# A change to a kernel

A Trainium2 kernel in Tile. Each change is traced through the code before it is run; then its result is given, and at the end why.

## The inputs

From the reference program:

~~~python
D_MODEL = 2048
BATCH = 1
SEQ = 256
DEPTH = 1
Q_BLOCK = 128
ROPE_THETA = 10000.0
NORM_EPS = 1e-6
MLA_HEADS = 8
MLA_NOPE_DIM = 128
MLA_ROPE_DIM = 64
MLA_V_DIM = 128
MLA_Q_LORA = 512
MLA_KV_LORA = 256
MLA_OUT = MLA_HEADS * MLA_V_DIM
DIFF_HEADS = 4
DIFF_HEAD_DIM = 128
DIFF_V_DIM = 2 * DIFF_HEAD_DIM
DIFF_W = DIFF_HEADS * 2 * DIFF_HEAD_DIM
DIFF_OUT = DIFF_HEADS * DIFF_V_DIM
MIX_WIDTH = MLA_OUT + DIFF_OUT
IN_SPLITS = (MLA_Q_LORA, MLA_KV_LORA, MLA_ROPE_DIM, DIFF_W, DIFF_W, DIFF_W)
IN_WIDTH = sum(IN_SPLITS)
MEM_TOKENS = 256
X_HEADS = 4
X_HEAD_DIM = 128
X_WIDTH = X_HEADS * X_HEAD_DIM
FFN_HIDDEN = int(math.ceil(8 * D_MODEL / 3 / 256) * 256)
kernel_name = "hybrid_mla_diffattn_parallel_heads_encoder"
_drawn_inputs = setup_inputs
def setup_inputs(seed: int = 0) -> dict:
    key = jax.random.key(seed)
    ks = iter(jax.random.split(key, 40))
    def dense(shape):
        return jax.random.normal(next(ks), shape, jnp.float32) * (shape[-2] ** -0.5)
    def gain(n):
        return 1.0 + 0.02 * jax.random.normal(next(ks), (DEPTH, n), jnp.float32)
    x = jax.random.normal(next(ks), (BATCH, SEQ, D_MODEL), jnp.float32)
    mem = jax.random.normal(next(ks), (BATCH, MEM_TOKENS, D_MODEL), jnp.float32)
    offsets = jax.random.randint(next(ks), (BATCH, 1), 0, 1024, dtype=jnp.int32)
    positions = jnp.arange(SEQ, dtype=jnp.int32)[None, :] + offsets
    return {
        "x": x,
        "mem": mem,
        "positions": positions,
        "g_mix": gain(D_MODEL),
        "w_in": dense((DEPTH, D_MODEL, IN_WIDTH)),
        "g_q_lat": gain(MLA_Q_LORA),
        "w_uq": dense((DEPTH, MLA_Q_LORA, MLA_HEADS * (MLA_NOPE_DIM + MLA_ROPE_DIM))),
        "g_kv_lat": gain(MLA_KV_LORA),
        "w_ukv": dense((DEPTH, MLA_KV_LORA, MLA_HEADS * (MLA_NOPE_DIM + MLA_V_DIM))),
        "lambda_q1": 0.1 * jax.random.normal(next(ks), (DEPTH, DIFF_HEAD_DIM), jnp.float32),
        "lambda_k1": 0.1 * jax.random.normal(next(ks), (DEPTH, DIFF_HEAD_DIM), jnp.float32),
        "lambda_q2": 0.1 * jax.random.normal(next(ks), (DEPTH, DIFF_HEAD_DIM), jnp.float32),
        "lambda_k2": 0.1 * jax.random.normal(next(ks), (DEPTH, DIFF_HEAD_DIM), jnp.float32),
        "g_diff_sub": gain(DIFF_V_DIM),
        "w_out": dense((DEPTH, MIX_WIDTH, D_MODEL)),
        "g_xattn": gain(D_MODEL),
        "g_mem": gain(D_MODEL),
        "w_xq": dense((DEPTH, D_MODEL, X_WIDTH)),
        "w_xk": dense((DEPTH, D_MODEL, X_WIDTH)),
        "w_xv": dense((DEPTH, D_MODEL, X_WIDTH)),
        "w_xo": dense((DEPTH, X_WIDTH, D_MODEL)),
        "g_ffn": gain(D_MODEL),
        "w_gate": dense((DEPTH, D_MODEL, FFN_HIDDEN)),
        "w_up": dense((DEPTH, D_MODEL, FFN_HIDDEN)),
        "w_down": dense((DEPTH, FFN_HIDDEN, D_MODEL)),
        "g_final": 1.0 + 0.02 * jax.random.normal(next(ks), (D_MODEL,), jnp.float32),
    }
def setup_inputs(seed=0):
    import zlib
    import numpy as np
    out = dict(_drawn_inputs(seed))
    spreads = {}
    factors = {'g_mix': 2.87,
     'g_q_lat': 8.0,
     'g_kv_lat': 8.0,
     'lambda_q1': 2.891,
     'g_diff_sub': 4.916,
     'g_xattn': 8.0,
     'g_mem': 8.0,
     'g_ffn': 4.186,
     'g_final': 2.716}
    for name, (base, spread) in spreads.items():
        noise = np.random.default_rng([zlib.crc32(name.encode()), seed]).standard_normal(out[name].shape)
        drawn = base * np.exp(spread * noise) if base else spread * noise
        out[name] = __import__('jax').numpy.asarray(drawn.astype(out[name].dtype))
    for name, factor in factors.items():
        out[name] = (out[name] * factor).astype(out[name].dtype)
    return out
~~~

## The kernel

This version passes the check below. Parts that the changes do not touch are left out, as marked.

~~~python
import math
from contextlib import ExitStack
import numpy as np
import concourse.bass as bass
import concourse.tile as tile
from concourse import mybir
from concourse.masks import make_identity
from concourse._compat import with_exitstack
F32 = mybir.dt.float32
F32R = mybir.dt.float32r
BF16 = mybir.dt.bfloat16
I32 = mybir.dt.int32
AF = mybir.ActivationFunctionType
ALU = mybir.AluOpType
AX = mybir.AxisListType
P = 128
S = 256
NT = S // P
D = 2048
KT = D // P
NH = 8
DN = 128
DR = 64
QL = 512
KVL = 256
DH = 4
DD = 128
DV = 256
XH = 4
XD = 128
FF = 5632
NFC = FF // 512
NPC = (FF - 512) // 1024
GU_KINDS = "PPWPWPPP"
DN_KINDS = "PP" + "PPPW" * NPC
PLAIN, SUMS = ((0, 0), (0, 1), (1, 0), (1, 1)), ((0, 1), (0, 0), (1, 1), (1, 0))
EPS = 1e-6
LAMBDA_INIT = 0.8 - 0.6 * math.exp(-0.3 * 0)
RMAGIC = 12582912.0
class Split:
    def __init__(self, h, l):
        self.h, self.l = h, l
    def __getitem__(self, idx):
        return Split(self.h[idx], self.l[idx])
def turn_constants(n=5):
    from fractions import Fraction
    pi = Fraction(314159265358979323846264338327950288419716939937510582097494459, 10**62)
    left = 1 / (2 * pi)
    parts = []
    for _ in range(n):
        e = math.floor(math.log2(abs(float(left))))
        q = Fraction(2) ** (e - 11)
        v = round(left / q) * q
        parts.append(float(v))
        left -= v
    return parts
@with_exitstack
def encoder_block(ctx: ExitStack, tc: tile.TileContext, a, out):
    nc = tc.nc
    PS = bass.MemoryType.PSUM
    const = ctx.enter_context(tc.tile_pool(name="const", bufs=1))
    wp = ctx.enter_context(tc.tile_pool(name="wp", bufs=3))
    act = ctx.enter_context(tc.tile_pool(name="act", bufs=24))
    sb = ctx.enter_context(tc.tile_pool(name="sb", bufs=2))
    small = ctx.enter_context(tc.tile_pool(name="small", bufs=4))
    pacc = ctx.enter_context(tc.tile_pool(name="pacc", bufs=4, space=PS))
    pps = ctx.enter_context(tc.tile_pool(name="pps", bufs=4, space=PS))
    tables = ExitStack()
    tp = tables.enter_context(tc.tile_pool(name="tp", bufs=1))
    def mm(o, l, r, start, stop):
        nc.tensor.matmul(o, l.h, r.h, start=start, stop=False)
        nc.tensor.matmul(o, l.h, r.l, start=False, stop=False)
        nc.tensor.matmul(o, l.l, r.h, start=False, stop=stop)
    last_split, last_cast = [None], [None]
    def split_into(dst, src, scale=None):
        if scale is None:
            last_cast[0] = nc.scalar.copy(out=dst.h, in_=src).ins
            last_split[0] = nc.vector.tensor_tensor(out=dst.l, in0=src, in1=dst.h.bitcast(F32), op=ALU.subtract).ins
        else:
            nc.scalar.activation(dst.h, src, AF.Copy, scale=scale)
            nc.vector.scalar_tensor_tensor(
                out=dst.l, in0=src, scalar=scale, in1=dst.h.bitcast(F32), op0=ALU.mult, op1=ALU.subtract
            )
    def act_tile(shape=(P, 4, S), name="act"):
        return Split(
            act.tile(list(shape), F32R, name=name + "_h", tag="act"),
            act.tile(list(shape), F32R, name=name + "_l", tag="act"),
        )
    def weights(src, fine=False, pool=None, before_k=None, cut=None, raw=None):
        nk, ncols = src.shape[1:]
        begun = raw is not None
        if not begun:
            raw = wp.tile([P, 2048], F32, name="wraw", tag="wraw", bufs=3)
        raw = raw[:, :nk * ncols].rearrange("p (k c) -> p k c", k=nk)
        step = 1 if fine else nk
        for k in range(0, nk, step):
            if before_k is not None:
                before_k(k)
            if begun and k == 0:
                continue
            tc.keep_in_program_order(nc.sync.dma_start(out=raw[:, k:k + step, :], in_=src[:, k:k + step, :]))
        ks = []
        step = max(1, 1024 // ncols // 2 * 2)
        for k in range(0, nk, step):
            n = min(step, nk - k)
            if pool:
                w = pool((P, n, ncols), "w")
            else:
                w = [wp.tile([P, 1024], F32R, name=x, tag=x, bufs=4)[:, :n * ncols].rearrange("p (k c) -> p k c", k=n)
                     for x in ("wh", "wl")]
                w = Split(*w)
            if fine:
                for j in range(n):
                    for c in ([slice(0, ncols)] if cut is None or k + j else [slice(0, cut), slice(cut, ncols)]):
                        split_into(w[:, j, c], raw[:, k + j, c])
            else:
                split_into(w, raw[:, k:k + n, :])
            ks += [w[:, j, :] for j in range(n)]
        return ks
    def project(actT, pieces, before=None, fine=0):
        accs = [pacc.tile([P, 512], F32, name="acc", tag="acc") for _ in range(NT)]
        ncols = pieces[0].shape[2]
        nk = sum(src.shape[1] for src in pieces)
        kt = 0
        for i, src in enumerate(pieces):
            if before is not None:
                before(i)
            for w in weights(src, i < fine):
                x = actT(kt)
                for tt in range(NT):
                    mm(accs[tt][:, :ncols], x[tt] if isinstance(x, tuple) else x[:, tt * P:(tt + 1) * P], w,
                       start=kt == 0, stop=kt == nk - 1)
                kt += 1
        return accs
    def nat(name):
        return sb.tile([P, 512], F32, name=name, tag="nat", bufs=7)
    def ps_tile(name):
        return pps.tile([P, 512], F32, name=name, tag="ps")
    def rstd_of(ms, eps, name):
        cols = ms.shape[-1]
        r = small.tile([P, cols], F32, name=name, tag=name, bufs=2)
        nc.vector.tensor_scalar(out=r, in0=ms, scalar1=eps, scalar2=None, op0=ALU.add)
        nc.gpsimd.tensor_tensor(out=r, in0=r, in1=mhalf[:, :cols], op=ALU.pow)
        return r
    def meansq(src, dst, cols, n):
        junk = sb.tile([P, 512], BF16, name="junk", tag="junk", bufs=1)
        nc.scalar.activation(junk[:, :cols], src, AF.Square, scale=n ** -0.5, accum_out=dst)
    LAT = KVL + DR
    lat_raw = wp.tile([P, 2048], F32, name="wraw", tag="wraw", bufs=3)
    for c0, c1 in ((0, QL), (QL, QL + LAT)):
        tc.keep_in_program_order(nc.scalar.dma_start(out=lat_raw[:, c0:c1], in_=a["w_in_lat"][0, :, 0, c0:c1]))
    warm = nat("warm")[:, :256]
    nc.vector.memset(warm, 0.0)
    first = small.tile([P, 1], F32, name="first", bufs=1)
    nc.scalar.copy(out=first, in_=warm[:, :1])
    warm = warm.bitcast(BF16)
    wps = pps.tile([P, 512], F32, name="wps", tag="ps")
    for _ in range(8):
        nc.tensor.matmul(wps, warm[:, :P], warm, start=True, stop=True)
    gains = const.tile([P, 74], F32, name="gains")
    g_mix, g_q, g_kv = gains[:, 0:16], gains[:, 16:20], gains[:, 20:22]
    g_x, g_m, g_f = gains[:, 22:38], gains[:, 38:54], gains[:, 54:70]
    NF = DR // 2 + DD // 2
    posi = const.tile([P, NT], I32, name="posi")
    invf = const.tile([P, NF], F32, name="invf")
    ident = const.tile([P, P], F32, name="ident")
    make_identity(nc, ident)
    mhalf = const.tile([P, 8], F32, name="mhalf")
    nc.gpsimd.memset(mhalf, -0.5)
    class Transposed:
        def __init__(self, src, g, name, first=None):
            self.src, self.g, self.name, self.pieces, self.first = src, g, name, [], first
        def load(self, i, k=0, n=4):
            if k == 0:
                self.pieces.append(act_tile(name=self.name))
            t = self.pieces[i]
            raw = act.tile([P, 4, S], F32, name="xraw", tag="act")
            tc.keep_in_program_order(nc.sync.dma_start(out=raw[:, :n, :], in_=self.src[i, :, k:k + n, :]))
            if i == k == 0 and self.first is not None:
                self.first()
            for j in range(n):
                kt = 4 * i + k + j
                split_into(t[:, k + j, :], raw[:, j, :], self.g[:, kt:kt + 1])
        def load_one(self, k):
            self.load(0, k, 1)
        def __call__(self, kt):
            return self.pieces[kt // 4][:, kt % 4, :]
    x_res = [const.tile([P, D], F32, name=f"xres{tt}") for tt in range(NT)]
    xss = small.tile([P, NT, 4], F32, name="xss", tag="xss", bufs=1)
    x0T = Transposed(a["xT"], g_mix, "x0T",
                     lambda: tc.keep_in_program_order(nc.sync.dma_start(out=gains, in_=a["gains"])))
    w_in = a["w_in"]
    acc_q = [pacc.tile([P, 512], F32, name="acc", tag="acc") for _ in range(NT)]
    acc_kv = [ps_tile("acckv") for _ in range(NT)]
    for i in range(8):
        if i == 1:
            x0T.load(0, 2, 2)
        elif i and i % 2 == 0:
            x0T.load(i // 2)
        if i == 3:
            tc.keep_in_program_order(nc.sync.dma_start(out=posi, in_=a["pos"]))
            tc.keep_in_program_order(nc.sync.dma_start(out=invf, in_=a["invf"].partition_broadcast(P)))
        if i >= 6:
            tc.keep_in_program_order(
                nc.sync.dma_start(out=x_res[i - 6], in_=a["x"][(i - 6) * P:(i - 5) * P, :]))
        for k, w in enumerate(weights(a["w_in_lat"][i], i == 0, before_k=x0T.load_one if i == 0 else None,
                                      cut=QL if i == 0 else None, raw=lat_raw if i == 0 else None)):
            xk = x0T(2 * i + k)
            for tt in range(NT):
                x = xk[:, tt * P:(tt + 1) * P]
                mm(acc_q[tt], x, w[:, :QL], i + k == 0, i == 7 and k == 1)
                mm(acc_kv[tt][:, :LAT], x, w[:, QL:], i + k == 0, i == 7 and k == 1)
    posf = const.tile([P, NT], F32, name="posf")
    nc.gpsimd.tensor_copy(out=posf, in_=posi)
    ang = tp.tile([P, NT, NF], F32, name="ang")
    for tt in range(NT):
        nc.gpsimd.tensor_scalar(out=ang[:, tt, :], in0=invf, scalar1=posf[:, tt:tt + 1], scalar2=None, op0=ALU.mult)
    a1r = tp.tile([P, NT, NF], F32R, name="a1r")
    nc.gpsimd.tensor_copy(out=a1r, in_=ang)
    a1 = a1r.bitcast(F32)
    a2 = tp.tile([P, NT, NF], F32, name="a2")
    nc.gpsimd.tensor_tensor(out=a2, in0=ang, in1=a1, op=ALU.subtract)
    turns = tp.tile([P, NT, NF], F32, name="turns")
    prod = tp.tile([P, NT, NF], F32, name="prod")
    def less_whole(dst, src):
        nc.gpsimd.tensor_scalar(out=ang, in0=src, scalar1=RMAGIC, scalar2=-RMAGIC, op0=ALU.add, op1=ALU.add)
        nc.gpsimd.tensor_tensor(out=dst, in0=src, in1=ang, op=ALU.subtract)
    cs = turn_constants()
    terms = [(a1, cs[4]), (a2, cs[3]), (a1, cs[3]), (a2, cs[2]), (a1, cs[2]), (a2, cs[1]), (a1, cs[1]), (a2, cs[0]),
             (a1, cs[0])]
    for n, (part, c) in enumerate(terms):
        dst = turns if n == 0 else prod
        nc.gpsimd.tensor_scalar(out=dst, in0=part, scalar1=c, scalar2=None, op0=ALU.mult)
        if n >= 4:
            less_whole(prod, prod)
        if n:
            nc.gpsimd.tensor_tensor(out=turns, in0=turns, in1=prod, op=ALU.add)
    less_whole(turns, turns)
    nc.gpsimd.tensor_scalar(out=prod, in0=turns, scalar1=0.25, scalar2=None, op0=ALU.add)
    less_whole(prod, prod)
    def rope(dst, src, c_t, s_t, heads, half):
        n = heads * 2 * half
        sv = src.rearrange("p (g t f) -> p g t f", g=heads, t=2)
        dv = dst.rearrange("p (g t f) -> p g t f", g=heads, t=2)
        tmp = nat("ropetmp")
        tv = tmp[:, :n].rearrange("p (g t f) -> p g t f", g=heads, t=2)
        for h in range(2):
            nc.vector.tensor_tensor(out=tv[:, :, h, :], in0=sv[:, :, 1 - h, :],
                                    in1=s_t[:, h, :].unsqueeze(1).to_broadcast([P, heads, half]), op=ALU.mult)
            nc.vector.tensor_tensor(out=dv[:, :, h, :], in0=sv[:, :, h, :],
                                    in1=c_t[:, h, :].unsqueeze(1).to_broadcast([P, heads, half]), op=ALU.mult)
        nc.vector.tensor_tensor(out=dst, in0=dst, in1=tmp[:, :n], op=ALU.add)
    def transposed(dst, src, tt, n, gain=None, raw=None):
        pt = ps_tile("pt")
        for j in range(n):
            nc.tensor.transpose(out=pt[:, j * P:(j + 1) * P], in_=src[:, j * P:(j + 1) * P], identity=ident)
        pv = pt[:, :n * P].rearrange("p (j t) -> p j t", t=P)
        if gain is not None:
            g = nat("gT").rearrange("p (j t) -> p j t", t=P) if raw is None else raw[:, :, tt * P:(tt + 1) * P]
            nc.vector.tensor_tensor(out=g[:, :n, :], in0=pv, in1=gain.unsqueeze(2).to_broadcast([P, n, P]),
                                    op=ALU.mult)
            pv = g[:, :n, :]
        split_into(dst[:, :n, tt * P:(tt + 1) * P], pv)
    def rms_rows(c, src, tt, width, n, name):
        nc.vector.tensor_scalar(out=c[:, :width], in0=src[:, :width], scalar1=rstd1[:, tt:tt + 1], scalar2=None,
                                op0=ALU.mult)
        ss = small.tile([P, 1], F32, name="ss", tag="ss")
        meansq(c[:, :n], ss, n, n)
        r = rstd_of(ss, EPS, name)
        nc.vector.tensor_scalar(out=c[:, :n], in0=c[:, :n], scalar1=r, scalar2=None, op0=ALU.mult)
    def diff_project(half, which):
        return project(x0T, [w_in[2 * which + half, i] for i in range(4)])
# ... lines 273 to 275 left out
    for tt in range(NT):
        for c in range(4):
            meansq(x_res[tt][:, c * 512:(c + 1) * 512], xss[:, tt, c:c + 1], 512, D)
    xs1 = small.tile([P, NT], F32, name="xs1", tag="xs1", bufs=1)
    nc.vector.reduce_sum(out=xs1, in_=xss, axis=AX.X)
    rstd1 = rstd_of(xs1, EPS, "rstd1")
    two_pi = float(np.nextafter(np.float32(2 * math.pi), np.float32(0)))
    cosr = const.tile([P, NT, 2, DR // 2], F32, name="cosr")
    sinr = const.tile([P, NT, 2, DR // 2], F32, name="sinr")
    cosd = const.tile([P, NT, 2, DD // 2], F32, name="cosd")
    sind = const.tile([P, NT, 2, DD // 2], F32, name="sind")
    def latents_normalized():
        cqs = [nat("cq") for _ in range(NT)]
        for tt in range(NT):
            rms_rows(cqs[tt], acc_q[tt], tt, QL, QL, "rq")
        with tc.issue_after(last_cast[0]):
            for c_t, s_t, f0, f1 in ((cosr, sinr, 0, DR // 2), (cosd, sind, DR // 2, NF)):
                for h in range(2):
                    nc.scalar.activation(s_t[:, :, h, :], turns[:, :, f0:f1], AF.Sin, scale=two_pi if h else -two_pi)
                    nc.scalar.activation(c_t[:, :, h, :], prod[:, :, f0:f1], AF.Sin, scale=two_pi)
        for t in (cosd, sind):
            for tt in range(NT):
                nc.gpsimd.tensor_scalar(out=t[:, tt], in0=t[:, tt], scalar1=rstd1[:, tt:tt + 1], scalar2=None,
                                        op0=ALU.mult)
        ckvs = [nat("ckv") for _ in range(NT)]
        for tt in range(NT):
            rms_rows(ckvs[tt], acc_kv[tt], tt, KVL + DR, KVL, "rkv")
        for tt in range(NT):
            transposed(cqT, cqs[tt], tt, 4, g_q)
        for tt in range(NT):
            c = ckvs[tt]
            kr = nat("kr")
            nc.gpsimd.memset(kr[:, 64:192], 0.0)
            rope(kr[:, 0:64], c[:, 256:320], cosr[:, tt], sinr[:, tt], 1, 32)
            nc.gpsimd.tensor_copy(out=kr[:, 192:256], in_=kr[:, 0:64])
            transposed(ckvT, c, tt, 2, g_kv)
            transposed(krT, kr, tt, 2)
# ... lines 313 to 315 left out
    soft = soft_pool.enter_context(tc.tile_pool(name="soft", bufs=2))
    def diff_rope(acc):
        t = act_tile(name="dT")
        for tt in range(NT):
            n = nat("dn")
            rope(n, acc[tt], cosd[:, tt], sind[:, tt], 4, 64)
            transposed(t, n, tt, 4)
        return t
    def values(accs, r=None, n=512):
        t = act_tile((P, NT, 512), name="val")
        for tt in range(NT):
            split_into(t[:, tt, :n], accs[tt][:, :n], None if r is None else r[:, tt:tt + 1])
        return t
    def stationary(wk, xT, nk, name):
        t = act_tile(name=name)
        for hp in range(2):
            ps = ps_tile(name)
            for j in range(2):
                h = hp * 2 + j
                for kt in range(nk):
                    mm(ps[:, j * S:(j + 1) * S], wk[kt][:, h * P:(h + 1) * P], xT[:, kt, :],
                       kt == 0, kt == nk - 1)
            split_into(t[:, 2 * hp:2 * hp + 2, :], ps.rearrange("p (j t) -> p j t", j=2))
        return t
    qrT = act_tile(name="qrT")
    acc = project(lambda kt: cqT[:, kt, :], [a["w_uq_r"]])
    qrs = []
    for tt in range(NT):
# ... lines 344 to 355 left out
    def scores(qs, ks):
        ps = ps_tile("psc")
        for tt in range(NT):
            for n, (q, k) in enumerate(zip(qs, ks)):
                mm(ps[:, tt * S:(tt + 1) * S], q[:, tt * P:(tt + 1) * P], k, n == 0, n == len(qs) - 1)
        return ps.rearrange("p (t k) -> p t k", t=NT)
    def softmax_parts(ps, scale):
        nm = small.tile([P, NT], F32, name="nm", tag="nm", bufs=4)
        nc.vector.tensor_reduce(out=nm, in_=ps, axis=AX.X, op=ALU.max, negate=True)
        nc.vector.tensor_scalar(out=nm, in0=nm, scalar1=scale, scalar2=None, op0=ALU.mult)
        e = soft.tile([P, NT, S], F32, name="e", tag="e", bufs=4)
        ssum = small.tile([P, NT], F32, name="ssum", tag="ssum", bufs=4)
        for tt in range(NT):
            nc.scalar.activation(e[:, tt, :], ps[:, tt, :], AF.Exp, bias=nm[:, tt:tt + 1], scale=scale,
                                 accum_out=ssum[:, tt:tt + 1])
        r = small.tile([P, NT], F32, name="rs", tag="rs", bufs=4)
        nc.vector.reciprocal(out=r, in_=ssum)
        return e, r
    def prob_T(p, t=None):
        pt = ps_tile("ppt")
        for kt in range(NT):
            for tt in range(NT):
                nc.tensor.transpose(out=pt[:, kt * S + tt * P:kt * S + (tt + 1) * P],
                                    in_=p[:, tt, kt * P:(kt + 1) * P], identity=ident)
        if t is None:
            t = Split(soft.tile([P, NT, S], F32R, name="pT_h", tag="pT_h", bufs=2),
                      soft.tile([P, NT, S], F32R, name="pT_l", tag="pT_l", bufs=2))
        split_into(t, pt.rearrange("p (k q) -> p k q", k=NT))
        return t
    def softmax(ps, scale):
        e, r = softmax_parts(ps, scale)
        for tt in range(NT):
            nc.vector.tensor_scalar(out=e[:, tt, :], in0=e[:, tt, :], scalar1=r[:, tt:tt + 1], scalar2=None,
                                    op0=ALU.mult)
        return e
    def heads_out(dst, pTs, v, h):
        po = ps_tile("po")
        for j in range(2):
            for kt in range(NT):
                mm(po[:, j * S:(j + 1) * S], v[:, kt, (h + j) * P:(h + j + 1) * P], pTs[j][:, kt, :],
                   kt == 0, kt == NT - 1)
        split_into(dst, po.rearrange("p (j t) -> p j t", j=2))
    mixT = []
    for hg in range(2):
        t = act_tile(name="mixT")
        mixT.append(t)
        for hp in range(2):
            ps = [scores([qT[hg][:, h, :], qrT[:, 2 * hg + hp, :]], [kT[hg][:, h, :], krT[:, h % 2, :]])
                  for h in (2 * hp, 2 * hp + 1)]
            pTs = [prob_T(softmax(s, (DN + DR) ** -0.5)) for s in ps]
            heads_out(t[:, 2 * hp:2 * hp + 2, :], pTs, vv[hg], 2 * hp)
    lamv = nat("lamv").rearrange("p (n f) -> p n f", n=4)
    tc.keep_in_program_order(nc.sync.dma_start(out=lamv, in_=a["lam"].partition_broadcast(P)))
    nc.gpsimd.tensor_tensor(out=lamv[:, 0::2, :], in0=lamv[:, 0::2, :], in1=lamv[:, 1::2, :], op=ALU.mult)
    ldot = const.tile([P, 2], F32, name="ldot")
    nc.vector.reduce_sum(out=ldot, in_=lamv[:, 0::2, :], axis=AX.X)
    lexp = const.tile([P, 2], F32, name="lexp")
    nc.scalar.activation(lexp, ldot, AF.Exp)
    neg_lam = const.tile([P, 1], F32, name="neg_lam")
    nc.vector.scalar_tensor_tensor(out=neg_lam, in0=lexp[:, 1:2], scalar=-LAMBDA_INIT, in1=lexp[:, 0:1],
                                   op0=ALU.add, op1=ALU.subtract)
    gdb = const.tile([P, DV], F32, name="gdb")
    tc.keep_in_program_order(nc.sync.dma_start(out=gdb, in_=a["g_diff_sub"].partition_broadcast(P)))
    nc.gpsimd.tensor_scalar(out=gdb, in0=gdb, scalar1=1.0 - LAMBDA_INIT, scalar2=None, op0=ALU.mult)
    def diff_attend(dq, dk, dv):
        mT = act_tile(name="diffT")
        ps_ = []
        for hh in range(2):
            (e1, r1), (e2, r2) = [
                softmax_parts(scores([dq[:, 2 * hh + c, :]], [dk[:, 2 * hh + c, :]]), DD ** -0.5) for c in range(2)]
            nr2 = small.tile([P, NT], F32, name="nr2", tag="nr2")
            nc.vector.tensor_scalar(out=nr2, in0=r2, scalar1=neg_lam, scalar2=None, op0=ALU.mult)
            for tt in range(NT):
                nc.vector.tensor_scalar(out=e1[:, tt, :], in0=e1[:, tt, :], scalar1=r1[:, tt:tt + 1], scalar2=None,
                                        op0=ALU.mult)
                nc.vector.scalar_tensor_tensor(out=e1[:, tt, :], in0=e2[:, tt, :], scalar=nr2[:, tt:tt + 1],
                                               in1=e1[:, tt, :], op0=ALU.mult, op1=ALU.add)
            ps_.append(e1)
        for hh in range(2):
            pT = prob_T(ps_[hh])
            po = ps_tile("pod")
            for tt in range(NT):
                for kt in range(NT):
                    mm(po[:, tt * DV:(tt + 1) * DV], pT[:, kt, tt * P:(tt + 1) * P],
                       dv[:, kt, hh * DV:(hh + 1) * DV], kt == 0, kt == NT - 1)
            ss = small.tile([P, NT], F32, name="ssd", tag="ssd")
            for tt in range(NT):
                meansq(po[:, tt * DV:(tt + 1) * DV], ss[:, tt:tt + 1], DV, DV)
            r = rstd_of(ss, 1e-5, "rd")
            on = nat("on")
            for tt in range(NT):
                nc.vector.scalar_tensor_tensor(out=on[:, tt * DV:(tt + 1) * DV], in0=po[:, tt * DV:(tt + 1) * DV],
                                               scalar=r[:, tt:tt + 1], in1=gdb, op0=ALU.mult, op1=ALU.mult)
            pt = ps_tile("pdt")
            for e in range(2):
                for tt in range(NT):
                    nc.tensor.transpose(out=pt[:, e * S + tt * P:e * S + (tt + 1) * P],
                                        in_=on[:, tt * DV + e * P:tt * DV + (e + 1) * P], identity=ident)
            split_into(mT[:, 2 * hh:2 * hh + 2, :], pt.rearrange("p (e t) -> p e t", e=2))
        return mT
    def add_out(accs, oc):
        for tt in range(NT):
            xs = x_res[tt][:, oc * 512:(oc + 1) * 512]
            nc.vector.tensor_tensor(out=xs, in0=xs, in1=accs[tt], op=ALU.add)
    def add_mix(piece_of, xT, n):
        for oc in range(4):
            add_out(project(xT, [piece_of(oc, i) for i in range(n)]), oc)
# ... lines 463 to 474 left out
    acc = project(mT, [a["w_xk"][i] for i in range(4)], before=mT.load)
    mss = small.tile([P, NT, 4], F32, name="mss", tag="mss", bufs=1)
    for tt in range(NT):
        for c in range(2):
            mn = act.tile([P, 1024], F32, name="mn", tag="act")
# ... lines 480 to 482 left out
    ms1 = small.tile([P, NT], F32, name="ms1", tag="ms1", bufs=1)
# ... lines 484 to 486 left out
    for tt in range(NT):
# ... lines 488 to 490 left out
    def residual_T(src_accs, gain, name, raws=None):
        pieces = []
        ssq = small.tile([P, NT, 4], F32, name=name + "ss", tag=name + "ss", bufs=1)
        for oc in range(4):
            accs = src_accs(oc)
            t = act_tile(name=name)
            if raws is not None:
                raws.append(act.tile([P, 4, S], F32, name=name + "_f", tag="act"))
            for tt in range(NT):
                xs = x_res[tt][:, oc * 512:(oc + 1) * 512]
                nc.vector.tensor_tensor(out=xs, in0=xs, in1=accs[tt], op=ALU.add)
                transposed(t, xs, tt, 4, gain[:, 4 * oc:4 * oc + 4], raws and raws[oc])
                meansq(xs, ssq[:, tt, oc:oc + 1], 512, D)
            pieces.append(t)
        s1 = small.tile([P, NT], F32, name=name + "s1", tag=name + "s1", bufs=1)
        nc.vector.reduce_sum(out=s1, in_=ssq, axis=AX.X)
        r = rstd_of(s1, EPS, name + "r")
        return (lambda kt: pieces[kt // 4][:, kt % 4, :]), r
    x1T, rstdx = residual_T(
        lambda oc: project(lambda kt: diff1[:, kt, :], [a["w_out"][1, oc, 1]]), g_x, "x1T")
    acc = project(x1T, [a["w_xq"][i] for i in range(4)])
    xqT = act_tile(name="xqT")
    for tt in range(NT):
        n = nat("xq")
        nc.vector.tensor_scalar(out=n, in0=acc[tt], scalar1=rstdx[:, tt:tt + 1], scalar2=None, op0=ALU.mult)
        transposed(xqT, n, tt, 4)
    pxT = [act_tile(name="pxT") for _ in range(2)]
# ... lines 518 to 522 left out
    for half in range(2):
        heads_out(xoT[:, 2 * half:2 * half + 2, :], [pxT[half][:, 0:2, :], pxT[half][:, 2:4, :]], xv, 2 * half)
    x2raw = []
    x2T, rstdf = residual_T(
        lambda oc: project(lambda kt: xoT[:, kt, :], [a["w_xo"][oc, 0]]), g_f, "x2T", x2raw)
    soft_pool.close()
    wsum = ctx.enter_context(tc.tile_pool(name="wsum", bufs=1))
    def pair_raw(src):
        raw = wp.tile([P, 2048], F32, name="wraw", tag="wraw", bufs=3)
        raw = raw.rearrange("p (b c) -> p b c", b=4)
        tc.keep_in_program_order(nc.sync.dma_start(out=raw, in_=src))
        return raw
    def w_tile(n=2, pool=None):
        pool, tags, bufs = (wp, ("wh", "wl"), 4) if pool is None else (pool, ("wh2", "wl2"), 1)
        return Split(*[pool.tile([P, 1024], F32R, name=x, tag=x, bufs=bufs)[:, :n * 512].rearrange(
            "p (b c) -> p b c", b=n) for x in tags])
    def split_blocks(src, pool=None):
        w = w_tile(src.shape[1], pool)
        split_into(w, src)
        return w
    class Pair:
        def __init__(self, plain=None, forms=None):
            self.plain, self.forms = plain, forms
        def at(self, k, tt):
            return self.plain[:, k, tt * P:(tt + 1) * P] if self.forms is None else self.forms[:, 2 * tt + k, :]
    def summed_pair(a0, a1, in_psum=False):
        f = act_tile((P, 8, P), name="forms")
        s = nat("sums").rearrange("p (n t) -> p n t", n=4)
        a21 = a1[:, 0, :]
        if in_psum:
            a21 = nat("a21")[:, :P]
            nc.scalar.copy(out=a21, in_=a1[:, 0, :])
        nc.vector.tensor_tensor(out=s[:, 0, :], in0=a21, in1=a1[:, 1, :], op=ALU.subtract)
        nc.vector.tensor_tensor(out=s[:, 1, :], in0=a0[:, 0, :], in1=s[:, 0, :], op=ALU.subtract)
        nc.vector.tensor_tensor(out=s[:, 2, :], in0=a0[:, 0, :], in1=a21, op=ALU.subtract)
        nc.vector.tensor_tensor(out=s[:, 3, :], in0=a0[:, 1, :], in1=s[:, 1, :], op=ALU.subtract)
        split_into(f[:, 0:2, :], a0)
        split_into(f[:, 2:4, :], a1)
        split_into(f[:, 4:8, :], s)
        return Pair(forms=f)
    def wide_project(pairs, src, order, leave, join):
        accs = [[pacc.tile([P, 512], F32, name="acc", tag="acc") for _ in range(2)] for _ in range(NT)]
        used = [[False] * 2 for _ in range(NT)]
        summed = [i for i in order if pairs[i].forms is not None]
        Q = {}
        for n, i in enumerate(order):
            stop = n == len(order) - 1
            raw = pair_raw(src[i])
            if i not in summed:
                w = [split_blocks(raw[:, 2 * k:2 * k + 2, :]) for k in range(2)]
                for tt in range(NT):
                    for oc in range(2):
                        for k in range(2):
                            mm(accs[tt][oc], pairs[i].at(k, tt), w[k][:, oc, :], not used[tt][oc], stop and k == 1)
                            used[tt][oc] = True
                continue
            if i == summed[0]:
                Q = {q: ps_tile(f"q{q}") for q in (1, 5, 7, 6)}
            t = wsum.tile([P, 4, 512], F32, name="tsum", tag="tsum", bufs=1)
            b11 = split_blocks(raw[:, 1:3, :])
            nc.vector.tensor_tensor(out=t[:, 0:2, :], in0=raw[:, 1:3, :],
                                    in1=raw[:, 0:1, :].to_broadcast([P, 2, 512]), op=ALU.add)
            t13 = split_blocks(t[:, 0:2, :])
            b21 = split_blocks(raw[:, 3:4, :])
            nc.vector.tensor_tensor(out=t[:, 2, :], in0=t[:, 0, :], in1=raw[:, 2, :], op=ALU.add)
            nc.vector.tensor_tensor(out=t[:, 3, :], in0=t[:, 2, :], in1=raw[:, 3, :], op=ALU.add)
            t24 = split_blocks(t[:, 2:4, :], wsum)
            own = i == summed[0], i == summed[-1]
            A11, A12, A21, A22, S5, S6, S7, S3 = [pairs[i].forms[:, n, :] for n in range(8)]
            mm(Q[1], A11, b11[:, 0, :], *own)
            mm(accs[0][1], S3, b11[:, 1, :], False, stop)
            mm(Q[5], S5, t13[:, 0, :], *own)
            mm(Q[7], S7, t13[:, 1, :], *own)
            mm(accs[0][0], A12, b21[:, 0, :], False, stop)
            mm(Q[6], S6, t24[:, 0, :], *own)
            mm(accs[1][0], A22, t24[:, 1, :], False, stop)
            if i == summed[-1]:
                leave(Q)
        for tt in range(NT):
            for oc in range(2):
                join(tt, oc, accs[tt][oc])
    def wide_result(pairs, src, order):
        res = []
        def leave(Q):
            res[:] = [act.tile([P, 2, 512], F32, name=f"res{tt}", tag="act") for tt in range(NT)]
            q1, x, v, y = res[0][:, 0, :], res[0][:, 1, :], res[1][:, 0, :], res[1][:, 1, :]
            nc.scalar.copy(out=q1, in_=Q[1])
            nc.vector.tensor_tensor(out=v, in0=Q[6], in1=q1, op=ALU.subtract)
            nc.vector.tensor_tensor(out=x, in0=Q[5], in1=v, op=ALU.add)
            nc.vector.tensor_tensor(out=v, in0=v, in1=Q[7], op=ALU.subtract)
            nc.vector.tensor_tensor(out=y, in0=Q[5], in1=v, op=ALU.add)
        def join(tt, oc, acc):
            r = res[tt][:, oc, :]
            nc.vector.tensor_tensor(out=r, in0=acc, in1=r, op=ALU.subtract if (tt, oc) == (1, 0) else ALU.add)
        wide_project(pairs, src, order, leave, join)
        return res
    def wide_add(pairs, src, order, oc0, done=None):
        def x(tt, oc):
            return x_res[tt][:, (oc0 + oc) * 512:(oc0 + oc + 1) * 512]
        def leave(Q):
            v, u = nat("v"), nat("u")
            nc.scalar.copy(out=u, in_=Q[1])
            nc.vector.tensor_tensor(out=v, in0=Q[6], in1=u, op=ALU.subtract)
            nc.vector.tensor_tensor(out=x(0, 0), in0=x(0, 0), in1=Q[1], op=ALU.add)
            nc.vector.tensor_tensor(out=u, in0=Q[5], in1=v, op=ALU.add)
            nc.vector.tensor_tensor(out=v, in0=v, in1=Q[7], op=ALU.subtract)
            nc.vector.tensor_tensor(out=x(1, 1), in0=x(1, 1), in1=Q[5], op=ALU.add)
            nc.vector.tensor_tensor(out=x(0, 1), in0=x(0, 1), in1=u, op=ALU.add)
            nc.vector.tensor_tensor(out=x(1, 0), in0=x(1, 0), in1=v, op=ALU.subtract)
            nc.vector.tensor_tensor(out=x(1, 1), in0=x(1, 1), in1=v, op=ALU.add)
        def join(tt, oc, acc):
            nc.vector.tensor_tensor(out=x(tt, oc), in0=x(tt, oc), in1=acc, op=ALU.add)
            if done is not None:
                done(tt, oc0 + oc)
        wide_project(pairs, src, order, leave, join)
    def normalized_pairs():
        rb = nat("rb")
        rps = ps_tile("rps")
        for tt in range(NT):
# ... lines 642 to 645 left out
        for xr in x2raw:
            nc.vector.tensor_tensor(out=xr, in0=xr, in1=rrow[:, :S].unsqueeze(1).to_broadcast([P, 4, S]), op=ALU.mult)
        pairs = []
        t, n = None, 4
        for i, kind in enumerate(GU_KINDS):
            xr = x2raw[i // 2][:, i % 2 * 2:i % 2 * 2 + 2, :]
            if kind == "P":
                if n == 4:
                    t, n = act_tile(name="x2n"), 0
                split_into(t[:, n:n + 2, :], xr)
                pairs.append(Pair(t[:, n:n + 2, :]))
                n += 2
            else:
                pairs.append(summed_pair(xr[:, :, :P], xr[:, :, P:]))
        return pairs
    def narrow_chunk(c):
        ga = project(x2T, [a["w_gate0"][0, i] for i in range(4)])
        xn = normalized_pairs()
        ua = project(x2T, [a["w_up0"][0, i] for i in range(4)])
        t = act_tile(name="hT")
        for tt in range(NT):
            r = rstdf[:, tt:tt + 1]
            sg = nat("sg")
            nc.scalar.activation(sg, ga[tt], AF.Sigmoid, scale=r)
            nc.vector.scalar_tensor_tensor(out=sg, in0=ga[tt], scalar=r, in1=sg, op0=ALU.mult, op1=ALU.mult)
            h = nat("h")
            nc.vector.scalar_tensor_tensor(out=h, in0=ua[tt], scalar=r, in1=sg, op0=ALU.mult, op1=ALU.mult)
            transposed(t, h, tt, 4)
        return [Pair(t[:, 0:2, :]), Pair(t[:, 2:4, :])], xn
    GU_SEQ = list(range(len(GU_KINDS)))
    def wide_chunk(c, spare):
        g = wide_result(xn, a["w_gu"][c, 0], GU_SEQ)
        for tt in range(NT):
            for oc in range(2):
                sg = nat("sg")
                gs = g[tt][:, oc, :]
                nc.scalar.activation(sg, gs, AF.Sigmoid)
                nc.vector.tensor_tensor(out=gs, in0=gs, in1=sg, op=ALU.mult)
        u = wide_result(xn, a["w_gu"][c, 1], GU_SEQ)
        t = act_tile(name="hT")
        pts = []
        for oc in range(2):
            for tt in range(NT):
                h = u[tt][:, oc, :]
                nc.vector.tensor_tensor(out=h, in0=h, in1=g[tt][:, oc, :], op=ALU.mult)
                if oc == 0:
                    transposed(t, h, tt, 4)
                    continue
                pt = ps_tile("pt")
                for j in range(4):
                    nc.tensor.transpose(out=pt[:, j * P:(j + 1) * P], in_=h[:, j * P:(j + 1) * P], identity=ident)
                pts.append(pt.rearrange("p (j t) -> p j t", t=P))
                split_into(spare[:, :, tt * P:(tt + 1) * P], pts[tt][:, 0:2, :])
        return [Pair(t[:, 0:2, :]), Pair(t[:, 2:4, :]), Pair(spare),
                summed_pair(pts[0][:, 2:4, :], pts[1][:, 2:4, :], True)]
    fss = small.tile([P, NT, 7], F32, name="fss", tag="fss", bufs=1)
# ... lines 702 to 704 left out
    for gi, (chunks, order) in enumerate(groups):
# ... lines 706 to 711 left out
        src = [a["w_dn"][h, pair0:pair0 + len(hp)] for h in range(2)]
# ... lines 713 to 717 left out
        gfb = [act.tile([P, 1024], F32, name="gfb", tag="act") for _ in range(2)]
        for c in range(2):
            nc.gpsimd.dma_start(out=gfb[c], in_=a["g_final"][:, c * 1024:(c + 1) * 1024].partition_broadcast(P))
        def final(tt, oc):
            xs = x_res[tt][:, oc * 512:(oc + 1) * 512]
            meansq(xs, fss[:, tt, oc:oc + 1], 512, D)
            nc.gpsimd.tensor_tensor(out=xs, in0=xs, in1=gfb[oc // 2][:, oc % 2 * 512:(oc % 2 + 1) * 512], op=ALU.mult)
        def xT(kt):
            return tuple(hp[kt // 2].at(kt % 2, tt) for tt in range(NT))
        wide_add(hp, src[0], order, 0, final)
        for oc in (2, 3):
# ... lines 729 to 734 left out
            accs = [(pacc.tile([P, 512], F32, name="acc", tag="acc"), ps_tile("acc2")) for _ in range(NT)]
# ... lines 736 to 738 left out
            def last_mm(tt, h, kt, w, stop):
                mm(accs[tt][h][:, :256], xT(kt)[tt], w[:, h * 256:(h + 1) * 256], kt == 0, stop)
# ... lines 741 to 749 left out
            for tt in range(NT):
# ... lines 751 to 763 left out
                rf = small.tile([P, 1], F32, name="rf", tag="rf")
# ... lines 765 to 774 left out
                nc.sync.dma_start(out=orow[:, 1152:], in_=xr[:, 1152:])
def _pieces(w, ncols=512, nk=4):
    k, n = w.shape
    return w.reshape(k // (nk * P), nk, P, n // ncols, ncols).transpose(3, 0, 2, 1, 4)
def _pairs(w, order):
    k, n = w.shape
    b = w.reshape(k // 256, 2, P, n // 1024, 2, 512).transpose(3, 0, 2, 1, 4, 5)
    return np.stack([np.stack([b[:, i, :, r, c] for r, c in (SUMS if kind == "W" else PLAIN)], axis=2)
                     for i, kind in enumerate(order)], axis=1)
def _by_partition(v):
    return v.reshape(-1, P).T
# ... lines 786 to 794 left out
    invf = np.concatenate(
        [(10000.0 ** (-np.arange(0, d, 2, dtype=np.float64) / d)).astype(np.float32) for d in (DR, DD)])
# ... lines 797 to 826 left out
def kernel(**inputs):
# ... lines 828 to 831 left out
    aps = {
        n: nc.dram_tensor(f"in_{n}", v.shape, mybir.dt.from_np(v.dtype), kind="ExternalInput").ap()
        for n, v in arrays.items()
    }
    out = nc.dram_tensor("out_0", (S, D), F32, kind="ExternalOutput").ap()
# ... lines 837 to 841 left out
~~~

## The check

Each version is built for the chip and then run in the instruction-level simulator with its race detector on. The run must end, and the outputs must be finite and agree with the reference within bounds. A version can fail by a data race, a semaphore race, a deadlock, NaN or inf, wrong values, a read of memory that it has not written, or a refusal by the build. The simulator fills memory that was never written with NaN and refuses most reads of bytes that still belong to an earlier tile. Tile gives a tile its slot at its first write; tiles of one tag take their slots in the order in which the code first writes them, while other ready work may be reordered; a deadlock over slots is found when the kernel is built. The race detector takes semaphore waits and drains, with what follows from them, as order. Queue order serves between TensorE's matmuls and transposes, except in the row-tile case below; on another engine it does not order a compute instruction's write after an earlier compute instruction's read, whatever the distance. It also counts as data races, when nothing orders them, two engines on one PSUM bank and 32-partition quadrant, reads included; two matmuls from different row tiles of one tiling mode into one bank and quadrant; and two Pool instructions in which different Q7 cores both read or both write the same 16 partitions, the cores being counted from each operand's start partition. A wait on an engine's compute instruction covers its earlier compute instructions. Most reads of SBUF or PSUM bytes last written under another tensor's name are refused, padding included.

## Change 1, to the kernel above

~~~diff
--- before.py
+++ after.py
@@ -59,12 +59,14 @@
     nc = tc.nc
     PS = bass.MemoryType.PSUM
     const = ctx.enter_context(tc.tile_pool(name="const", bufs=1))
-    wp = ctx.enter_context(tc.tile_pool(name="wp", bufs=3))
+    wp = ctx.enter_context(tc.tile_pool(name="wp", bufs=1))
     act = ctx.enter_context(tc.tile_pool(name="act", bufs=24))
     sb = ctx.enter_context(tc.tile_pool(name="sb", bufs=2))
     small = ctx.enter_context(tc.tile_pool(name="small", bufs=4))
     pacc = ctx.enter_context(tc.tile_pool(name="pacc", bufs=4, space=PS))
     pps = ctx.enter_context(tc.tile_pool(name="pps", bufs=4, space=PS))
+    attention = ExitStack()
+    early = attention.enter_context(tc.tile_pool(name="early", bufs=1))
     tables = ExitStack()
     tp = tables.enter_context(tc.tile_pool(name="tp", bufs=1))
     def mm(o, l, r, start, stop):
@@ -86,11 +88,32 @@
             act.tile(list(shape), F32R, name=name + "_h", tag="act"),
             act.tile(list(shape), F32R, name=name + "_l", tag="act"),
         )
+    class Ring:
+        def __init__(self, name, cols, dtype):
+            self.name, self.cols, self.dtype, self.slots, self.made = name, cols, dtype, [], 0
+        def more(self, pool, n):
+            self.slots = [(pool, f"{self.name}{self.made + i}") for i in range(n)] + self.slots
+            self.made += n
+        def less(self, pool):
+            self.slots = [x for x in self.slots if x[0] is not pool]
+        def next(self, name=None):
+            self.slots.append(self.slots.pop(0))
+            pool, tag = self.slots[-1]
+            return pool.tile([P, self.cols], self.dtype, name=name or self.name, tag=tag, bufs=1)
+    w_raw, w_high, w_low = Ring("wraw", 2048, F32), Ring("wh", 1024, F32R), Ring("wl", 1024, F32R)
+    w_raw.more(wp, 3)
+    w_high.more(wp, 4)
+    w_low.more(wp, 4)
+    nats = Ring("nat", 512, F32)
+    nats.more(sb, 3)
+    nats.more(early, 4)
+    def split_tile(n, ncols):
+        return Split(*[ring.next()[:, :n * ncols].rearrange("p (k c) -> p k c", k=n) for ring in (w_high, w_low)])
     def weights(src, fine=False, pool=None, before_k=None, cut=None, raw=None):
         nk, ncols = src.shape[1:]
         begun = raw is not None
         if not begun:
-            raw = wp.tile([P, 2048], F32, name="wraw", tag="wraw", bufs=3)
+            raw = w_raw.next()
         raw = raw[:, :nk * ncols].rearrange("p (k c) -> p k c", k=nk)
         step = 1 if fine else nk
         for k in range(0, nk, step):
@@ -103,12 +126,7 @@
         step = max(1, 1024 // ncols // 2 * 2)
         for k in range(0, nk, step):
             n = min(step, nk - k)
-            if pool:
-                w = pool((P, n, ncols), "w")
-            else:
-                w = [wp.tile([P, 1024], F32R, name=x, tag=x, bufs=4)[:, :n * ncols].rearrange("p (k c) -> p k c", k=n)
-                     for x in ("wh", "wl")]
-                w = Split(*w)
+            w = pool((P, n, ncols), "w") if pool else split_tile(n, ncols)
             if fine:
                 for j in range(n):
                     for c in ([slice(0, ncols)] if cut is None or k + j else [slice(0, cut), slice(cut, ncols)]):
@@ -133,7 +151,7 @@
                 kt += 1
         return accs
     def nat(name):
-        return sb.tile([P, 512], F32, name=name, tag="nat", bufs=7)
+        return nats.next(name)
     def ps_tile(name):
         return pps.tile([P, 512], F32, name=name, tag="ps")
     def rstd_of(ms, eps, name):
@@ -146,7 +164,7 @@
         junk = sb.tile([P, 512], BF16, name="junk", tag="junk", bufs=1)
         nc.scalar.activation(junk[:, :cols], src, AF.Square, scale=n ** -0.5, accum_out=dst)
     LAT = KVL + DR
-    lat_raw = wp.tile([P, 2048], F32, name="wraw", tag="wraw", bufs=3)
+    lat_raw = w_raw.next()
     for c0, c1 in ((0, QL), (QL, QL + LAT)):
         tc.keep_in_program_order(nc.scalar.dma_start(out=lat_raw[:, c0:c1], in_=a["w_in_lat"][0, :, 0, c0:c1]))
     warm = nat("warm")[:, :256]
@@ -161,8 +179,8 @@
     g_mix, g_q, g_kv = gains[:, 0:16], gains[:, 16:20], gains[:, 20:22]
     g_x, g_m, g_f = gains[:, 22:38], gains[:, 38:54], gains[:, 54:70]
     NF = DR // 2 + DD // 2
-    posi = const.tile([P, NT], I32, name="posi")
-    invf = const.tile([P, NF], F32, name="invf")
+    posi = early.tile([P, NT], I32, name="posi")
+    invf = early.tile([P, NF], F32, name="invf")
     ident = const.tile([P, P], F32, name="ident")
     make_identity(nc, ident)
     mhalf = const.tile([P, 8], F32, name="mhalf")
@@ -210,7 +228,7 @@
                 x = xk[:, tt * P:(tt + 1) * P]
                 mm(acc_q[tt], x, w[:, :QL], i + k == 0, i == 7 and k == 1)
                 mm(acc_kv[tt][:, :LAT], x, w[:, QL:], i + k == 0, i == 7 and k == 1)
-    posf = const.tile([P, NT], F32, name="posf")
+    posf = early.tile([P, NT], F32, name="posf")
     nc.gpsimd.tensor_copy(out=posf, in_=posi)
     ang = tp.tile([P, NT, NF], F32, name="ang")
     for tt in range(NT):
@@ -280,10 +298,10 @@
     nc.vector.reduce_sum(out=xs1, in_=xss, axis=AX.X)
     rstd1 = rstd_of(xs1, EPS, "rstd1")
     two_pi = float(np.nextafter(np.float32(2 * math.pi), np.float32(0)))
-    cosr = const.tile([P, NT, 2, DR // 2], F32, name="cosr")
-    sinr = const.tile([P, NT, 2, DR // 2], F32, name="sinr")
-    cosd = const.tile([P, NT, 2, DD // 2], F32, name="cosd")
-    sind = const.tile([P, NT, 2, DD // 2], F32, name="sind")
+    cosr = early.tile([P, NT, 2, DR // 2], F32, name="cosr")
+    sinr = early.tile([P, NT, 2, DR // 2], F32, name="sinr")
+    cosd = early.tile([P, NT, 2, DD // 2], F32, name="cosd")
+    sind = early.tile([P, NT, 2, DD // 2], F32, name="sind")
     def latents_normalized():
         cqs = [nat("cq") for _ in range(NT)]
         for tt in range(NT):
@@ -414,7 +432,7 @@
     neg_lam = const.tile([P, 1], F32, name="neg_lam")
     nc.vector.scalar_tensor_tensor(out=neg_lam, in0=lexp[:, 1:2], scalar=-LAMBDA_INIT, in1=lexp[:, 0:1],
                                    op0=ALU.add, op1=ALU.subtract)
-    gdb = const.tile([P, DV], F32, name="gdb")
+    gdb = early.tile([P, DV], F32, name="gdb")
     tc.keep_in_program_order(nc.sync.dma_start(out=gdb, in_=a["g_diff_sub"].partition_broadcast(P)))
     nc.gpsimd.tensor_scalar(out=gdb, in0=gdb, scalar1=1.0 - LAMBDA_INIT, scalar2=None, op0=ALU.mult)
     def diff_attend(dq, dk, dv):
@@ -526,20 +544,19 @@
     x2T, rstdf = residual_T(
         lambda oc: project(lambda kt: xoT[:, kt, :], [a["w_xo"][oc, 0]]), g_f, "x2T", x2raw)
     soft_pool.close()
-    wsum = ctx.enter_context(tc.tile_pool(name="wsum", bufs=1))
-    def pair_raw(src):
-        raw = wp.tile([P, 2048], F32, name="wraw", tag="wraw", bufs=3)
-        raw = raw.rearrange("p (b c) -> p b c", b=4)
-        tc.keep_in_program_order(nc.sync.dma_start(out=raw, in_=src))
-        return raw
-    def w_tile(n=2, pool=None):
-        pool, tags, bufs = (wp, ("wh", "wl"), 4) if pool is None else (pool, ("wh2", "wl2"), 1)
-        return Split(*[pool.tile([P, 1024], F32R, name=x, tag=x, bufs=bufs)[:, :n * 512].rearrange(
-            "p (b c) -> p b c", b=n) for x in tags])
-    def split_blocks(src, pool=None):
-        w = w_tile(src.shape[1], pool)
-        split_into(w, src)
-        return w
+    nats.less(early)
+    attention.close()
+    late = ctx.enter_context(tc.tile_pool(name="late", bufs=1))
+    w_high.more(late, 3)
+    w_low.more(late, 3)
+    def split_blocks(x):
+        blocks = []
+        for i in range(0, x.shape[1], 2):
+            n = min(2, x.shape[1] - i)
+            w = split_tile(n, 512)
+            split_into(w, x[:, i:i + n, :])
+            blocks += [w[:, j, :] for j in range(n)]
+        return blocks
     class Pair:
         def __init__(self, plain=None, forms=None):
             self.plain, self.forms = plain, forms
@@ -567,35 +584,34 @@
         Q = {}
         for n, i in enumerate(order):
             stop = n == len(order) - 1
-            raw = pair_raw(src[i])
+            raw = w_raw.next().rearrange("p (b c) -> p b c", b=4)
+            tc.keep_in_program_order(nc.sync.dma_start(out=raw, in_=src[i]))
             if i not in summed:
-                w = [split_blocks(raw[:, 2 * k:2 * k + 2, :]) for k in range(2)]
+                w = split_blocks(raw)
                 for tt in range(NT):
                     for oc in range(2):
                         for k in range(2):
-                            mm(accs[tt][oc], pairs[i].at(k, tt), w[k][:, oc, :], not used[tt][oc], stop and k == 1)
+                            mm(accs[tt][oc], pairs[i].at(k, tt), w[2 * k + oc], not used[tt][oc], stop and k == 1)
                             used[tt][oc] = True
                 continue
             if i == summed[0]:
                 Q = {q: ps_tile(f"q{q}") for q in (1, 5, 7, 6)}
-            t = wsum.tile([P, 4, 512], F32, name="tsum", tag="tsum", bufs=1)
-            b11 = split_blocks(raw[:, 1:3, :])
-            nc.vector.tensor_tensor(out=t[:, 0:2, :], in0=raw[:, 1:3, :],
-                                    in1=raw[:, 0:1, :].to_broadcast([P, 2, 512]), op=ALU.add)
-            t13 = split_blocks(t[:, 0:2, :])
-            b21 = split_blocks(raw[:, 3:4, :])
-            nc.vector.tensor_tensor(out=t[:, 2, :], in0=t[:, 0, :], in1=raw[:, 2, :], op=ALU.add)
-            nc.vector.tensor_tensor(out=t[:, 3, :], in0=t[:, 2, :], in1=raw[:, 3, :], op=ALU.add)
-            t24 = split_blocks(t[:, 2:4, :], wsum)
+            t = late.tile([P, 3, 512], F32, name="tsum", tag="tsum", bufs=1)
+            for o, x, y in ((t[:, 0, :], raw[:, 0, :], raw[:, 2, :]), (raw[:, 0, :], raw[:, 0, :], raw[:, 1, :])):
+                nc.vector.tensor_tensor(out=o, in0=x, in1=y, op=ALU.add)
+            t1, b11, b22, b21 = split_blocks(raw)
+            for o, x, y in ((t[:, 1, :], raw[:, 0, :], raw[:, 2, :]), (t[:, 2, :], t[:, 1, :], raw[:, 3, :])):
+                nc.vector.tensor_tensor(out=o, in0=x, in1=y, op=ALU.add)
+            t3, t2, t4 = split_blocks(t)
             own = i == summed[0], i == summed[-1]
             A11, A12, A21, A22, S5, S6, S7, S3 = [pairs[i].forms[:, n, :] for n in range(8)]
-            mm(Q[1], A11, b11[:, 0, :], *own)
-            mm(accs[0][1], S3, b11[:, 1, :], False, stop)
-            mm(Q[5], S5, t13[:, 0, :], *own)
-            mm(Q[7], S7, t13[:, 1, :], *own)
-            mm(accs[0][0], A12, b21[:, 0, :], False, stop)
-            mm(Q[6], S6, t24[:, 0, :], *own)
-            mm(accs[1][0], A22, t24[:, 1, :], False, stop)
+            mm(Q[1], A11, b11, *own)
+            mm(Q[5], S5, t1, *own)
+            mm(accs[0][1], S3, b22, False, stop)
+            mm(accs[0][0], A12, b21, False, stop)
+            mm(Q[7], S7, t3, *own)
+            mm(Q[6], S6, t2, *own)
+            mm(accs[1][0], A22, t4, False, stop)
             if i == summed[-1]:
                 leave(Q)
         for tt in range(NT):
@@ -666,8 +682,7 @@
         for tt in range(NT):
             r = rstdf[:, tt:tt + 1]
             sg = nat("sg")
-            nc.scalar.activation(sg, ga[tt], AF.Sigmoid, scale=r)
-            nc.vector.scalar_tensor_tensor(out=sg, in0=ga[tt], scalar=r, in1=sg, op0=ALU.mult, op1=ALU.mult)
+            nc.scalar.activation(sg, ga[tt], AF.Silu, scale=r)
             h = nat("h")
             nc.vector.scalar_tensor_tensor(out=h, in0=ua[tt], scalar=r, in1=sg, op0=ALU.mult, op1=ALU.mult)
             transposed(t, h, tt, 4)
@@ -677,10 +692,7 @@
         g = wide_result(xn, a["w_gu"][c, 0], GU_SEQ)
         for tt in range(NT):
             for oc in range(2):
-                sg = nat("sg")
-                gs = g[tt][:, oc, :]
-                nc.scalar.activation(sg, gs, AF.Sigmoid)
-                nc.vector.tensor_tensor(out=gs, in0=gs, in1=sg, op=ALU.mult)
+                nc.scalar.activation(g[tt][:, oc, :], g[tt][:, oc, :], AF.Silu)
         u = wide_result(xn, a["w_gu"][c, 1], GU_SEQ)
         t = act_tile(name="hT")
         pts = []
~~~

### Trace

1. Hunks in order.
 - Pools: `wp` default `bufs` 3 to 1; new pool `early` (bufs=1) opened below `tp`.
 - `Ring`: one tag per slot, bufs=1, taken in rotation. `w_raw` has 3 slots, `w_high` and `w_low` 4 each, `nats` 3 in `sb` plus 4 in `early`.
 - `weights`, `lat_raw` and `nat` draw from the rings.
 - `posi`, `invf`, `posf`, `cosr`, `sinr`, `cosd`, `sind`, `gdb` move from `const` to `early`.
 - After attention: `nats.less(early)`, `attention.close()`, pool `late` with 3 more `wh`/`wl` slots; `pair_raw`, `w_tile` and `wsum` go.
 - `wide_project`: sums reordered, `raw[:, 0, :]` overwritten in place, `tsum` shrinks to 3 blocks.
 - `AF.Silu` replaces Sigmoid and multiply, twice.

2. Ring mechanics. `self.slots.append(self.slots.pop(0))` moves the front slot to the back and returns it. With 7 slots, the slot given at call n is given again at call n+7, whether or not it is free. Before, the tag `nat` with `bufs=7` could give a new tile any free slot. Now each tag holds one slot, so a new tile's first write must wait until every accessor of the tile seven calls earlier has finished. Does any tile live across seven `nat` calls? Each cluster of calls has to be counted.

3. The weight rings first. In `weights` with ncols 512 and nk 4, `step` is 2, giving two `wh` and two `wl` tiles per piece. The matmuls that read them are written straight after. The fifth tile waits on the first tile's matmuls, which need nothing newer. In `wide_project` a W trip takes 2 tiles for `raw` and 2 for `t` from 7 slots, all read in that trip. `raw` is consumed inside its trip too. The weight rings always make progress.

4. Sum algebra. `SUMS` puts b12, b11, b22, b21 in raw blocks 0 to 3. Old: Q5 takes b11+b12, Q7 takes b22+b12, Q6 takes b11+b12+b22, and `accs[1][0]` takes that plus b21. New: `t[:, 0]` = raw0+raw2 = b12+b22; raw0 becomes b12+b11; `t[:, 1]` = raw0+raw2 = all three; `t[:, 2]` adds raw3. The unpacking `t1, b11, b22, b21` and `t3, t2, t4` gives Q5 t1, Q7 t3, Q6 t2, `accs[1][0]` t4. Each matches. `split_blocks(t)` takes blocks 0:2 then 2:3, all written. The write of raw0 after its read by the preceding vector instruction is a tile-tracked WAR dependency, so its wait is generated.

5. `nats` in `latents_normalized`. The calls are `cqs = [nat("cq") ...]` twice, then `ckvs = [nat("ckv") ...]` twice. Number the calls after ckv1. `transposed(cqT, cqs[tt], tt, 4, g_q)` has a gain and no `raw`, so it calls `nat("gT")`: calls 1 and 2. For tt=0: `kr = nat("kr")` is 3, `rope` calls `nat("ropetmp")` which is 4, and `transposed(ckvT, c, tt, 2, g_kv)` calls `nat("gT")` which is 5. `transposed(krT, kr, tt, 2)` has no gain and makes no call. For tt=1: `kr` is 6 and `ropetmp` is 7.

6. So tt=1's `ropetmp` receives the slot of ckv1. `rms_rows` and `meansq` make no `nat` call, since `junk` has its own tag in `sb`. The count is relative to ckv1, so calls made before the function do not shift it. With absolute slots, if the function follows `warm` (nat3) directly: cq on nat4 and nat5, ckv on nat6 and nat0, gT on nat1 and nat2, kr0 on nat3, ropetmp0 on nat4, gT on nat5, kr1 on nat6, ropetmp1 on nat0. kr1 on ckv0's slot is harmless: ckv0's readers are all in trip 0, written before it.

7. Is ckv1 finished when ropetmp1 is first written? In trip tt=1, `c = ckvs[1]` and `rope(kr[:, 0:64], c[:, 256:320], ...)` runs `nc.vector.tensor_tensor(out=tv[:, :, h, :], in0=sv[:, :, 1 - h, :], ...)`. Its output is ropetmp1 and its input `sv` is a view of ckv1. It is the first write of ropetmp1, hence the instruction that needs the slot. ckv1's release waits on all accessors of ckv1, and this instruction is one. The instruction therefore waits for a release that waits for the instruction itself. The later `transposed(ckvT, c, tt, 2, g_kv)` also reads ckv1 and holds the release back.

8. Can reordering break it? The read of ckv1 and the first write of ropetmp1 are one instruction, so no schedule separates them. The tag has bufs=1, so there is no second slot. The old pool avoided this because a finished cq, gT or kr slot could be taken. The cycle is found when slots are allocated, at build.

9. Space. Late phase in bytes, padding to 32: const printed 17344 (gains 320, ident 512, mhalf 32, x_res 16384, three small ones 96); wp 3·8192+8·4096 = 57344; act 24·4096 = 98304; sb 3·2048+1024 = 7168; late 6·4096+6144 = 30720; small about 1700. The sum is about 212580 against about 208 KiB. It fits narrowly on the printed lines; left-out tiles might tip it, which cannot be settled here.

10. Pool closing. `attention` opened before `tables` and `soft_pool`, and closes after `soft_pool.close()`. `cosd` and `gdb` are last read in attention. With three `nats` slots left, `summed_pair` needs `sums` and `a21`, and `leave` needs `v` and `u`: enough. The body of `normalized_pairs` around `rb` is partly left out.

11. Silu runs as an ordinary ScalarE function, from PSUM or in place in SBUF. The Trainium skill's ScalarE page lists it among the activation functions. In the wide case it computes g·sigmoid(g); in the narrow case `scale=r` gives r·g·sigmoid(r·g), as before.

12. Weighing. The self-wait of ropetmp1 on ckv1's slot is certain on every schedule. The narrow space total is only a possibility. The algebra and activations hold. The forecast is a slot deadlock found at build.

Verdict before the run: it deadlocks (chance of passing: 4 in 100).

### Result

The version deadlocked.

~~~text
DeadlockException: Deadlock detected!
Tile ropetmp_710 (needed by I-711, InstTensorTensor from kernel.py::266) is waiting for a slot of tag 'nat0' of pool 'sb' (bufs=1); all of that tag's slots are held by ckv_652.
Tile wh_965 (needed by I-967, InstTensorCopy from kernel.py::79) is waiting for a slot of tag 'wh2' of pool 'wp' (bufs=1); all of that tag's slots are held by wh_821.
Tile wh_969 (needed by I-971, InstTensorCopy from kernel.py::79) is waiting for a slot of tag 'wh3' of pool 'wp' (bufs=1); all of that tag's slots are held by wh_825.
Tile wh_1031 (needed by I-1033, InstTensorCopy from kernel.py::79) is waiting for a slot of tag 'wh0' of pool 'wp' (bufs=1); all of that tag's slots are held by wh_901.
Tile lamv_1421 (needed by I-1422, InstDMACopy from kernel.py::426) is waiting for a slot of tag 'nat6' of pool 'early' (bufs=1); all of that tag's slots are held by kr_708.
Tile acc_1067 (needed by I-1075, InstMatmult from kernel.py::73) is waiting for a slot of tag 'acc' (without tag= or offset=, a tile's tag is its name) of pool 'pacc' (bufs=4); all of that tag's slots are held by acc_517, acc_518, acc_937, acc_938.
If the tiles on a line above must be live at the same time, raise bufs= for their tag or give some of them another tag.
  line 849, in kernel: with tile.TileContext(nc, schedule_with_timeline_sim=True) as tc:
~~~

## Trying a fix

Steps 5 to 7 found it: `ropetmp_710` needs `nat0`, held by `ckv_652`, its own input through `rope`. Moving the two `cqT` transposes above `ckvs` puts ropetmp1 five calls after ckv1, with no extra slot in a tight budget. The other lines likely queue behind it.

~~~diff
--- before.py
+++ after.py
@@ -316,9 +316,9 @@
                 nc.gpsimd.tensor_scalar(out=t[:, tt], in0=t[:, tt], scalar1=rstd1[:, tt:tt + 1], scalar2=None,
                                         op0=ALU.mult)
+        for tt in range(NT):
+            transposed(cqT, cqs[tt], tt, 4, g_q)
         ckvs = [nat("ckv") for _ in range(NT)]
         for tt in range(NT):
             rms_rows(ckvs[tt], acc_kv[tt], tt, KVL + DR, KVL, "rkv")
-        for tt in range(NT):
-            transposed(cqT, cqs[tt], tt, 4, g_q)
         for tt in range(NT):
             c = ckvs[tt]
~~~

After ckv1 the calls are kr, ropetmp, gT, kr, ropetmp, gT: six, so the ring returns to its slot only after its last reader. The call total is unchanged, so later slots stay put. `acc_kv` holds two `ps` slots during the cq transposes and two remain. The risk is a hidden second fault: left-out `nat` calls on three late slots, or the narrow late space total. Chance of passing: 80 in 100.

The patched version passed the check.

The pass confirms that the reorder removes the deadlock, and that it hid no second fault that the check can find; the patched version was not run on a chip. It cures the fault and keeps the rings and all seven `nat` slots. The cq transposes lose their place after the `ckv` normalizations in the code, and a new tile can still wait on its fixed slot while another is free. That the other lines queued behind was a guess at left-out code; the pass fits it.

## Why change 1 failed

A tile's slot is freed only after all its accessors, so an instruction that first writes a tile and reads the holder of its only slot waits for itself. The rule comes from the code, the behaviour of slots given under the check, and the message. Before the change, `tag="nat", bufs=7` protected these lines, since `ropetmp` could take any slot whose tile was finished.

On a chip. The build stops while the instructions are being ordered, so no program exists and nothing reaches a chip.

The trace in hindsight. Steps 5 to 8 decided it and hold. The absolute slots of step 6, conditional on `warm` being the only earlier call, agree with the message.

The patched version keeps the weight rings of step 3, the sums of step 4, the pool closings of step 10 and both Silu lines of step 11, so its pass bears those steps out in the simulator. It leaves every pool's size alone, so the space doubt of step 9 is settled too: the left-out tiles fit. The three fixed `nat` slots of step 10 also suffice. Steps 9 and 10 leaned partly on left-out lines and said so.

To carry over. When a tag with several slots is replaced by single-slot tags taken in rotation, count the calls between a tile's creation and its last use. If the tile that gets its slot next is first written by an instruction that itself still uses the old tile, or by one that a use of the old tile depends on, the build deadlocks.
